# A change to a kernel

A Trainium2 kernel in raw Bass. Each change is traced through the code before it is run; then its result is given, and at the end why.

## The inputs

From the reference program:

~~~python
D_MODEL = 1024
BATCH = 1
SEQ = 128
DEPTH = 1
DEC_BATCH = 1
DEC_SEQ = 1024
PAST_LEN = 128
GRID_W = 64
MLA_HEADS = 4
MLA_NOPE = 128
MLA_ROPE = 64
MLA_QK = MLA_NOPE + MLA_ROPE
MLA_V = 128
Q_RANK = 512
KV_RANK = 256
ROPE_AXIS = MLA_ROPE // 2
ROPE_BASE = 10000.0
Q_BLOCK = 128
RET_HEADS = 4
RET_DK = 128
RET_DV = 128
RET_CHUNK = 128
IN_SIZES = (Q_RANK, KV_RANK, MLA_ROPE, RET_HEADS * RET_DK, RET_HEADS * RET_DK, RET_HEADS * RET_DV, RET_HEADS * RET_DV)
IN_DIM = Q_RANK + KV_RANK + MLA_ROPE + 2 * RET_HEADS * RET_DK + 2 * RET_HEADS * RET_DV
MIX_DIM = MLA_HEADS * MLA_V + RET_HEADS * RET_DV
PEER_HEADS = 8
PEER_QDIM = 256
PEER_HALF = PEER_QDIM // 2
N_KEYS = 128
N_EXPERTS = N_KEYS * N_KEYS
PEER_TOPK = 16
PEER_BLOCK = 128
EPS = 1e-6
kernel_name = "hybrid_mla_retention_peer_diffusion_step"
~~~

The reference program's inputs, by name, type and shape:

~~~text
x_prompt: float32 [1, 128, 1024]
x_sample: float32 [1, 1024, 1024]
c: float32 [1, 1024]
cache_ckv: float32 [1, 1, 128, 256]
cache_krope: float32 [1, 1, 128, 64]
state_ret: float32 [1, 1, 2, 4, 128, 128]
c_ctx: float32 [1024]
w_ada: float32 [1, 1024, 6144]
b_ada: float32 [1, 6144]
norm1_w: float32 [1, 1024]
w_in: float32 [1, 1024, 2880]
q_norm_w: float32 [1, 512]
w_uq: float32 [1, 512, 768]
kv_norm_w: float32 [1, 256]
w_ukv: float32 [1, 256, 1024]
q_head_norm_w: float32 [1, 192]
k_head_norm_w: float32 [1, 192]
ret_decay_logit: float32 [1, 2, 4]
ret_gn_w: float32 [1, 512]
w_out: float32 [1, 1024, 1024]
norm2_w: float32 [1, 1024]
w_pq: float32 [1, 1024, 2048]
sub_keys1: float32 [1, 128, 128]
sub_keys2: float32 [1, 128, 128]
u_table: float32 [1, 16384, 1024]
v_table: float32 [1, 16384, 1024]
~~~

## The kernel

This version passes the check below. Parts that the changes do not touch are left out, as marked.

~~~python
import itertools
import numpy as np
import concourse.bass as bass
from concourse import mybir
from contextlib import ExitStack
F32 = mybir.dt.float32
F32R = mybir.dt.float32r
U16 = mybir.dt.uint16
U32 = mybir.dt.uint32
BF16 = mybir.dt.bfloat16
F16 = mybir.dt.float16
ALU = mybir.AluOpType
ACT = mybir.ActivationFunctionType
AX = mybir.AxisListType
P = 128
D = 1024
KD = D // P
# ... lines 18 to 34 left out
SUMS = sum(n * w for n, w in SUM_ROWS)
# ... lines 36 to 38 left out
SPARSE = 3
# ... lines 40 to 64 left out
def column_constants():
    p = np.arange(P, dtype=np.float32)
    cols = np.stack([p + 1, P - p, P - 1 - p, p, np.full(P, EPS, np.float32), np.full(P, P, np.float32)], 1)
    widths = np.concatenate([np.full(n, w) for n, w in SUM_ROWS])
    starts = np.concatenate([[0], np.cumsum(widths)[:-1]])
    return np.concatenate([cols, np.tile(starts, (P, 1))], 1).astype(np.float32)
def rope_constants():
# ... lines 72 to 76 left out
    for axis, pos in enumerate((t // GRID_W, t % GRID_W)):
        ang = pos.astype(np.float32)[:, None] * freqs
        cos, sin = np.cos(ang).astype(np.float32), np.sin(ang).astype(np.float32)
        at = axis * 2 * nf
        out[1:TILES, :, 0, at:at + 2 * nf] = np.concatenate([cos, cos], 1).reshape(8, P, 2 * nf)
        out[1:TILES, :, 1, at:at + 2 * nf] = np.concatenate([-sin, sin], 1).reshape(8, P, 2 * nf)
    return np.ascontiguousarray(out.transpose(1, 0, 2, 3))
class Links:
    def __init__(self, eng, sem):
        self.eng, self.sem, self.base, self.n = eng, sem, 0, 0
    def at(self, base):
# ... lines 88 to 108 left out
def hold_clock(nc, keep, bank, n):
    for _ in range(n):
        nc.tensor.matmul(bank, keep.ident, keep.grid[:].rearrange("p a c -> p (a c)"), start=True, stop=True)
# ... lines 112 to 114 left out
    def sb(self, name, shape, dt=F32):
        return self.stack.enter_context(self.nc.sbuf_tensor(name, shape, dt))
    def ps(self, name, shape, dt=F32):
        return self.stack.enter_context(self.nc.psum_tensor(name, shape, dt))
def stage_modulation(nc, sem, m, keep, a):
    CHUNKS, ORDER = 12, (1, 0, 4, 3, 2, 5)
# ... lines 121 to 157 left out
    KP = KD // 4
    at = lambda c: ORDER[c // 2] * D + c % 2 * 512
    with nc.Block() as block:
        @block.sync
        def _(sp):
            def load(u):
                wait_count(sp, ada_lo_full, u - DEPTH + 1)
                c, q = divmod(u, QUARTERS)
                sp.dma_start(wada[u % DEPTH][:], wv[:, q * KU:(q + 1) * KU, at(c):at(c) + 512]).then_inc(raw_in[u % DEPTH], 16)
# ... lines 167 to 188 left out
        def _(pool):
            for q in range(4):
                part, raw = slice(q * KP, (q + 1) * KP), keep.w_raw[q % 2]
                pool.wait_ge(keep.w_in_in[q % 2], q // 2 * 16 + 16)
                pool.sem_inc(waited, 1)
                nc.gpsimd.tensor_copy(keep.w_hi[0][:, part, :], raw[:]).then_inc(first_hi, 1)
                pool.wait_ge(first_hi, q + 1)
                nc.gpsimd.tensor_sub(keep.w_lo[0][:, part, :], raw[:], keep.w_hi[0][:, part, :].bitcast(F32)).then_inc(first_split, 1)
# ... lines 197 to 240 left out
        def _(dve):
# ... lines 242 to 269 left out
            def biased(c):
# ... lines 271 to 273 left out
                nc.vector.tensor_add(mrow[c % 3], prow[0:4, c % 2, :], bias[:, at(c):at(c) + 512]).then_inc(rows_done, 1)
# ... lines 275 to 313 left out
        def _(act):
# ... lines 315 to 325 left out
            def squares(t):
                act.wait_ge(x_in[t], 16)
                nc.scalar.activation(hT[:].rearrange("p k c -> p (k c)"), xt[t], ACT.Square, accum_out=st[t][:, 0:1]).then_inc(ss, 1)
                act.wait_ge(ss, t + 1)
                nc.scalar.activation(st[t][:, 1:2], st[t][:, 0:1], ACT.Sqrt, scale=1.0 / D, bias=keep.cols[:, 4:5]).then_inc(rms, 1)
# ... lines 331 to 339 left out
            def gates(c):
                part, half = c // 2 - 4, slice(c % 2 * 512, c % 2 * 512 + 512)
                act.wait_ge(gate_full, c - 7)
                act.wait_ge(xn_full, 2)
                nc.scalar.activation(gate_rows[:, part, half], pgate[0:2, c % 2, :], ACT.Copy).then_inc(gate_kept, 1)
                if c % 2:
                    act.wait_ge(gate_kept, c - 7)
                    act.dma_start(keep.gate_dram[part], gate_rows[:, part]).then_inc(keep.gate_out, 16)
            for u in range(UNITS):
# ... lines 349 to 355 left out
                if u == 7:
                    squares(0)
                    squares(1)
# ... lines 359 to 368 left out
def stage_project(nc, sem, m, keep, a):
    CHUNKS, PARTS = IN_DIM // CHUNK, 4
    KP = KD // PARTS
# ... lines 372 to 406 left out
    with nc.Block() as block:
# ... lines 408 to 442 left out
        def _(pool):
            def split(c, s):
# ... lines 445 to 449 left out
                for q in range(PARTS):
                    part, raw = slice(q * KP, (q + 1) * KP), keep.w_raw[q % 2]
                    pool.wait_ge(keep.w_in_in[q % 2], c * (PARTS // 2 * 16) + (q // 2 * 16 + 16))
                    pool.sem_inc(waited, 1)
                    nc.gpsimd.tensor_copy(w_hi[s][:, part, :], raw[:]).then_inc(whi_full, 1)
                    pool.wait_ge(whi_full, c * PARTS + q + 1)
                    nc.gpsimd.tensor_sub(w_lo[s][:, part, :], raw[:], w_hi[s][:, part, :].bitcast(F32)).then_inc(w_full, 1)
            chunks(pool, split)
        @block.scalar
        def _(act):
            act.sem_inc(z_read, 3)
            def squares(t):
                s = t % 2
                act.wait_ge(x_in[s], t // 2 * 16)
                nc.scalar.activation(h_hi[t][:].rearrange("p k c -> p (k c)"), xt[s][:], ACT.Square, accum_out=st[s][:, 0:1]).then_inc(ss_done, 1)
                act.wait_ge(ss_done, t + 1)
                nc.scalar.activation(st[s][:, 1:2], st[s][:, 0:1], ACT.Sqrt, scale=1.0 / D, bias=keep.cols[:, 4:5]).then_inc(rms_done, 1)
# ... lines 467 to 476 left out
            def evict(c, t):
                act.wait_ge(z_full, (c + 1) * TILES + t + 1)
                bank = pz[t % 3]
                if isinstance(c, int) and c < 2:
                    nc.scalar.activation(keep.z1[:, t, c * CHUNK:(c + 1) * CHUNK], bank[:, 0:CHUNK], ACT.Copy).then_inc(z_read, 1)
                    return
                if isinstance(c, int):
                    nc.scalar.activation(keep.z1[:, t, 2 * CHUNK:Z_ATT], bank[:, 0:CHUNK - CUT], ACT.Copy)
                    wait_count(act, z_out[t % 3], t // 3 * 16)
                    nc.scalar.activation(zs[t % 3][:, 0:CUT], bank[:, CHUNK - CUT:CHUNK], ACT.Copy).then_inc(z_read, 1)
# ... lines 487 to 490 left out
                nc.scalar.activation(zs[t % 3][:], bank[:, 0:CHUNK], ACT.Copy).then_inc(z_read, 1)
# ... lines 492 to 496 left out
            for full in (ss_done, rms_done, mod_full):
                act.sem_inc(full, FIRST)
            squares(FIRST)
            for t in range(TILES):
                if t >= FIRST:
                    if t + 1 < TILES:
                        squares(t + 1)
# ... lines 504 to 517 left out
        def _(dve):
# ... lines 519 to 525 left out
            for full in (rstd_done, xn_full, hi_full, h_full):
                dve.sem_inc(full, FIRST)
# ... lines 528 to 571 left out
def stage_qkv(nc, named, m, keep, a):
# ... lines 573 to 614 left out
    with nc.Block() as block:
# ... lines 616 to 631 left out
        def _(pool):
# ... lines 633 to 651 left out
            for half in keep.q_halves:
                for b, other in enumerate((slice(ROPE, 2 * ROPE), slice(0, ROPE))):
                    last = nc.gpsimd.memset(half[other, 12 + b:16:2].bitcast(F32), 0.0)
# ... lines 655 to 660 left out
        def _(act):
# ... lines 662 to 706 left out
            def key_columns(t):
                cols = slice(t * P, (t + 1) * P)
# ... lines 709 to 718 left out
            def query_rest(t):
# ... lines 720 to 722 left out
                for b, own in enumerate((slice(0, ROPE), slice(ROPE, 2 * ROPE))):
# ... lines 724 to 744 left out
        def _(dve):
# ... lines 746 to 786 left out
            def query_low(t):
# ... lines 788 to 790 left out
                half = keep.q_halves[t % 2]
                nc.vector.tensor_sub(half[:, 4:8], pf[0][:], half[:, 0:4].bitcast(F32)).then_inc(qn_lo_kept, 1)
            def heads(t):
# ... lines 794 to 827 left out
                cols = slice(t * P, (t + 1) * P)
# ... lines 829 to 853 left out
        def _(pe):
# ... lines 855 to 875 left out
            def query(t):
# ... lines 877 to 880 left out
                for b in range(2):
                    cols = slice(b * 2 * QK, (b + 1) * 2 * QK)
# ... lines 883 to 938 left out
def stage_attention(nc, sem, m, keep, a):
# ... lines 940 to 963 left out
    late = lambda n: sum(whole(x) for x in range(n + 1))
# ... lines 965 to 967 left out
    with nc.Block() as block:
# ... lines 969 to 986 left out
        def _(pe):
            def scores(n, cuts):
# ... lines 989 to 995 left out
                for b in cuts:
# ... lines 997 to 999 left out
                    out, at = ps_s[n % 2][:, b, 0:width], first_key(n) * P + b * CUT3
                    keys = slice(at, at + width)
# ... lines 1002 to 1068 left out
        def _(dve):
# ... lines 1070 to 1080 left out
            def scaled(n):
                t, h = order[n]
                dve.wait_ge(rec_done, n + 1)
                dve.wait_ge(o_full, n + 1)
                nc.vector.tensor_scalar(keep.mix[:, t, h * P:(h + 1) * P], ps_o, sst[n % HEADS][:, 3:4], None, ALU.mult).then_inc(o_read, 1)
# ... lines 1086 to 1093 left out
            for n in range(N):
                maxima(n + 2)
                inverse(n)
                scaled(n)
                for p in range(len(pieces) * min(n, ENDS) // ENDS, len(pieces) * min(n + 1, ENDS) // ENDS):
                    turn_keys(p)
def key_pieces():
    done = (IN_DIM // CHUNK - 1) * EARLY_PIECES // 2
    return [(b, part) for b in range(N_KEYS // 4) for part in range(2 if b < done else 0, KD // PIECE)]
def turned_piece(nc, rows, raw):
    return nc.vector.transpose(rows.rearrange("p f k (r e) -> p e k f r", e=4), raw.rearrange("p e k (c f) -> p e k f c", f=4))
def wait_count(eng, sem, count):
    if not isinstance(count, int) or count > 0:
        eng.wait_ge(sem, count)
def stage_retention(nc, sem, m, keep, a):
# ... lines 1109 to 1159 left out
    with nc.Block() as block:
# ... lines 1161 to 1238 left out
        def _(pe):
# ... lines 1240 to 1273 left out
            def result(t):
# ... lines 1275 to 1284 left out
                for h in range(HEADS):
                    v = slice(h * P, (h + 1) * P)
# ... lines 1287 to 1368 left out
        def _(dve):
# ... lines 1370 to 1372 left out
            def chain(n):
# ... lines 1374 to 1376 left out
                for h in range(HEADS):
                    v = slice(h * P, (h + 1) * P)
# ... lines 1379 to 1398 left out
            def state(t):
# ... lines 1400 to 1408 left out
                for h in range(HEADS):
                    v = slice(h * P, (h + 1) * P)
                    last = nc.vector.scalar_tensor_tensor(out=s_f[:, v], in0=s_f[:, v], scalar=keep.cdec[:, h:h + 1],
                                                          in1=bank_s[:, h, :], op0=ALU.mult, op1=ALU.add)
                last.then_inc(sf_next, 1)
            def turn(t):
                if t < 0:
                    masked(0)
                    return
                dve.wait_ge(o_full, t + 1)
                wait_count(dve, var_full, t)
                for h in range(HEADS):
                    last = nc.vector.bn_stats(stats[:, h, :], bank_o[t % BANKS][:, h, :])
                last.then_inc(stats_full, 1)
                state(t)
                masked(t + 1)
                dve.wait_ge(stats_full, t + 1)
                wait_count(dve, on_full, t - 1)
                dve.sem_inc(waited, 1)
                for h in range(HEADS):
                    last = nc.vector.bn_aggr(mv[t % 2][:, h, :], stats[:, h, :])
                last.then_inc(var_full, 1)
                normalised(t - 1)
            def normalised(t):
                if t < 0:
                    return
                dve.wait_ge(std_full, t + 1)
                nc.vector.reciprocal(rs[:, 1, :], rs[:, 0, :]).then_inc(rec_full, 1)
                dve.wait_ge(rec_full, t + 1)
                wait_count(dve, mix_done, t)
                for h in range(HEADS):
                    last = nc.vector.tensor_scalar(on[:, h, :], bank_o[t % BANKS][:, h, :], mv[t % 2][:, h, 0:1], rs[:, 1, h:h + 1], ALU.subtract, ALU.mult)
                last.then_inc(on_full, 1)
                dve.wait_ge(on_full, t + 1)
                dve.wait_ge(sg_full, t * 2 + 2)
                nc.vector.tensor_mul(keep.mix[:, t, HV:2 * HV], on[:].rearrange("p h c -> p (h c)"), sg[t % GATES][:]).then_inc(mix_done, 1)
            order(chain, early, turn)
            normalised(TILES - 1)
            dve.wait_ge(mix_done, TILES)
# ... lines 1448 to 1454 stand in the diff
    sc = keep.mix[:, 2:4].rearrange("p t (g k) -> p (t g) k", k=P)
    xn, hs, mT, x1, small = keep.mix[:, 4], turned_place(5), turned_place(6), keep.mix[:, 7], keep.mix[:, 8]
    st = m.sb("st2", [P, 3])
    wc_lo, hs_hi, hs_lo = m.sb("wc_lo", [P, KD, G // 2, P], F32R), m.sb("hs_hi", [P, KD, P], F32R), m.sb("hs_lo", [P, KD, P], F32R)
    top = small[:, 0:G * TOPK].rearrange("p (g k) -> p g k", g=G)
    idx = m.sb("idx", [P, G, TOPK], U32)
    idxf = m.sb("idxf", [P, G, TOPK], F16)
    best = small[:, G * TOPK:G * TOPK + PAIRS].rearrange("p (h k) -> p h k", h=PEER_HEADS)
    selab = small[:, G * TOPK + PAIRS:G * TOPK + 3 * PAIRS].bitcast(U32).rearrange("p (a h k) -> p a h k", a=2, h=PEER_HEADS)
    sel, column = selab[:, 0], selab[:, 1]
    fifteen, fifteen_full = m.sb("fifteen", [P, 1], U32), sem("fifteen_full")
    mask = m.sb("column_mask", [P, PEER_HEADS, TOPK], U32)
    step1 = m.sb("step1", [P, PEER_HEADS, TOPK], F16)
    selabf = m.sb("sel_abf", [P, 2, PAIRS], F16)
    marks = m.sb("marks", [P, 2, TOPK, PAIRS], F16)
    pairs = small[:, G * TOPK + 3 * PAIRS:G * TOPK + 6 * PAIRS].rearrange("p (a h k) -> p a h k", a=3, h=PEER_HEADS)
    sums = m.sb("sums", [P, 2, PEER_HEADS])
    pT = m.ps("pT2", [P, KD, P])
    po = m.ps("po", [P, 2, 512])
# ... lines 1474 to 1480 stand in the diff
    hs_hi_full, hs_lo_full, wc_hi_full = sem("hs_hi_full"), sem("hs_lo_full"), sem("wc_hi_full")
    cand = whole(sc)[:, 0:PEER_HEADS * SUMS].rearrange("p (h c) -> p h c", h=PEER_HEADS)
    hot = keep.mix[:, 0:2, :].rearrange("p t c -> p (t c)").bitcast(F16).rearrange("p (s c x) -> p s c x", s=2, c=TOPK)
    READ = 3
    RAWS, ROWS, FIRST_PIECES = 3, 2, 9
    pieces = key_pieces()[-LATE_PIECES:]
    turned_at = lambda x: x.rearrange("p (e k c) -> p e k c", e=4, k=PIECE)
    raws = [turned_at(keep.pairsT[:].rearrange("p r t -> p (r t)")[:, i * D:(i + 1) * D]) for i in range(RAWS)]
    rows = [turned_at(marks[:, i].rearrange("p c x -> p (c x)").bitcast(F32)) for i in range(ROWS)]
    uT = a["uT"].rearrange("(m a) p k i -> m (a p) k i", a=4).rearrange("m (x e) k i -> m x e k i", e=4)
    u_rows = keep.u_rows.rearrange("(m x f) (k d) -> m x f k d", x=P, f=4, k=KD)
    piece_of = lambda src, p: src[pieces[p][0]][:, :, pieces[p][1] * PIECE:(pieces[p][1] + 1) * PIECE]
    u_in, row_out = [sem(f"late_keys_in{i}") for i in range(RAWS)], [sem(f"late_keys_out{i}") for i in range(ROWS)]
    turned, marks_full = sem("late_keys_turned"), sem("marks_full")
    sk_in, wp_in = sem("sk_in"), [sem(f"wp_in{i}") for i in range(PLACES)]
    wc_full, wc_read_a, wc_read_d = sem("wc_full"), sem("wc_read_a"), sem("wc_read_d")
    mx_full, mt_full, mT_full, mT_copied, po_full, x_in, x1_full, x1_out, ss, rms, rec, xn_full = (
        sem(x) for x in ("mx_full", "mt_full", "mT_full", "mT_copied", "po_full", "xt2_in", "x1_full", "x1_out", "ss2", "rms2", "rec2", "xn2_full"))
    ht_full, hs_full, h2_out, psc_full, sc_full, dve_t, e_in, e_out, pairs_full, pt_full, pairs_read, gated, idxf_full, step_full, hot_full, picked = (
        sem(x) for x in ("ht_full", "hs_full", "h2_out", "psc_full", "sc_full", "topk_dve", "e_in", "e_out",
                         "pairs_full", "pairsT_full", "pairs_read", "gated", "idxf_full", "step_full", "hot_full", "picked"))
    waited = sem("sort_waited")
    group = slice(DENSE_AT, DENSE_AT + GROUP * P)
    upper_full, lower_full = sem("shares_upper"), sem("shares_lower")
    LINKS, LATE, SPLIT = 20, 6, 4
    psc_half, sc_half = sem("psc_half"), sem("sc_half")
    last_tile = lambda t: isinstance(t, int) and t == TILES - 1
    GT, U_RING, ACT_RING = GROUP * P, 3, 4
    spare = w_out[:].rearrange("p k d -> p (k d)")
    h_late = spare[:, 0:KD * GT].rearrange("p (k t) -> p k t", k=KD)
    u_late = [spare[:, KD * GT + i * D:KD * GT + (i + 1) * D].rearrange("p (k c) -> p k c", k=KD) for i in range(U_RING)]
    act_late = [spare[:, KD * GT + U_RING * D + i * GT:KD * GT + U_RING * D + (i + 1) * GT] for i in range(ACT_RING)]
    h_late_in, u_late_in = sem("h_late_in"), [sem(f"u_late_in{i}") for i in range(U_RING)]
    late_full, late_gelu, late_out = sem("late_full"), sem("late_gelu"), [sem(f"late_out{i}") for i in range(ACT_RING)]
    xv = a["x"].rearrange("(t p) d -> t p d", p=P)
    wpv = a["w_pqT"].rearrange("(g p) d -> g p d", p=P)
    with nc.Block() as block:
        @block.sync
# ... lines 1519 to 1527 stand in the diff
                if not (isinstance(t, int) and t == 0):
                    sp.wait_ge(x1_out, t * 16)
                    sp.wait_ge(xn_full, t)
                    sp.sem_inc(waited, 1)
                    sp.dma_start(x1[:], xv[t]).then_inc(x_in, 16)
                sp.wait_ge(x1_full, t + 1)
                sp.dma_start(keep.x1_dram[t], x1[:]).then_inc(x1_out, 16)
                sp.wait_ge(hs_full, t + 1)
                sp.dma_start(keep.h2_dram[:, :, bass.ds(t * P, P)], hs[:]).then_inc(h2_out, 16)
            tile(0)
            with sp.Fori(1, TILES) as t:
                tile(t)
            sp.wait_ge(x1_out, 16 * TILES)
            sp.wait_ge(po_full, TILES)
            def load_late(i):
                wait_count(sp, late_full, i - U_RING + 1)
                sp.dma_start(u_late[i % U_RING], a["uT"][N_KEYS - AHEAD + i]).then_inc(u_late_in[i % U_RING], 16)
            for i in range(U_RING):
                load_late(i)
            sp.wait_ge(h2_out, 16 * TILES)
            sp.dma_start(h_late, keep.h2_dram[:, :, T - GT:T]).then_inc(h_late_in, 16)
            for i in range(U_RING, AHEAD_SORTED):
                load_late(i)
            for i in range(ACT_RING):
                sp.wait_ge(late_out[i], 16 * len(range(i, AHEAD_SORTED, ACT_RING)))
        def in_turns(eng, columns, scores, before, sort):
            before()
            def turn(t, projects=True, transposes=True, sorts=True):
                columns(t, projects, transposes)
                scores(t)
                if sorts:
                    sort(t - 1)
            turn(0, sorts=False)
            for t in range(1, READ):
                turn(t)
            with eng.Fori(READ, TILES - 2) as t:
                turn(t)
# ... lines 1565 to 1568 left out
        def _(pool):
# ... lines 1570 to 1596 left out
            def lower_h(t):
                pool.wait_ge(hs_hi_full, t + 1)
                nc.gpsimd.tensor_sub(hs_lo[:], hs[:], hs_hi[:].bitcast(F32)).then_inc(hs_lo_full, 1)
# ... lines 1600 to 1643 left out
            nc.gpsimd.tensor_sub(keep.parts[:, 1, 0:GT], keep.rest, keep.parts[:, 0, 0:GT]).then_inc(lower_full, 1)
            pool.wait_ge(lower_full, 1)
        @block.tensor
        def _(pe):
            pe.sem_inc(pt_full, 1)
            def transpose_mix(t):
                if isinstance(t, int) and t < SPILLED:
                    pe.wait_ge(mx_full, t + 1)
                else:
                    pe.wait_ge(mx_in, (t - SPILLED) * 16 + 16)
                rows = keep.mix[:, 0, D // 2:D] if isinstance(t, int) and t == 0 else mx[:]
                if isinstance(t, int) and t == 1:
                    pe.wait_ge(mT_full, 1)
                elif not (isinstance(t, int) and t == 0):
                    pe.wait_ge(hs_full, t - 1)
                    pe.wait_ge(pairs_read, t - 1)
                for k in range(KH):
                    last = nc.tensor.transpose(pT[:, KH + k, :], rows[:, k * P:(k + 1) * P], keep.ident)
                last.then_inc(mt_full, 1)
            def project(t):
                pe.wait_ge(mT_full, t + 1)
                if isinstance(t, int) and t < SPILLED:
                    pe.wait_ge(mT_copied, t + 1)
                else:
                    pe.wait_ge(mT_in, (t - SPILLED) * 16 + 16)
                wait_count(pe, gated, t)
                for half in range(2):
                    for k in range(KD):
                        last = nc.tensor.matmul(po[:, half, :], mT[:, k, :], w_out[:, k, half * 512:(half + 1) * 512], start=k == 0, stop=k == KD - 1)
                last.then_inc(po_full, 1)
            def transpose_h(t):
                pe.wait_ge(xn_full, t + 1)
                pe.wait_ge(mT_full, min(t + 2, TILES) if isinstance(t, int) else t + 2)
                wait_count(pe, pairs_read, t)
                for k in range(KD):
                    last = nc.tensor.transpose(pT[:, k, :], xn[:, k * P:(k + 1) * P], keep.ident)
                last.then_inc(ht_full, 1)
# ... lines 1681 to 1687 stand in the diff
                for b in banks:
                    groups = slice(4 * b - SPLIT_G, 4 * b - SPLIT_G + 4)
                    for k in range(KD):
                        nc.tensor.matmul(psc[:, 4 * b:4 * b + 4, :], hs_hi[:, k, :], wc_hi[:, k, groups, :], start=k == 0, stop=False)
                        nc.tensor.matmul(psc[:, 4 * b:4 * b + 4, :], hs_hi[:, k, :], wc_lo[:, k, groups, :], start=False, stop=False)
                pe.wait_ge(hs_lo_full, t + 1)
                for b in banks:
                    groups = slice(4 * b - SPLIT_G, 4 * b - SPLIT_G + 4)
                    for k in range(KD):
                        last = nc.tensor.matmul(psc[:, 4 * b:4 * b + 4, :], hs_lo[:, k, :], wc_hi[:, k, groups, :], start=False, stop=k == KD - 1)
                return last
            def pairs_to_columns(t):
                pe.wait_ge(pairs_full, t + 1)
                pe.wait_ge(hs_full, min(t + READ + 1, TILES) if isinstance(t, int) else t + (READ + 1))
                pe.wait_ge(pairs_read, t + READ)
                for n in range(3):
                    last = nc.tensor.transpose(pT[:, n, :], pairs[:, n].rearrange("p h k -> p (h k)"), keep.ident)
                last.then_inc(pt_full, 1)
            def before():
                pe.wait_ge(keep.w_out_in, 32)
                transpose_mix(0)
                project(0)
                transpose_mix(1)
# ... lines 1711 to 1717 stand in the diff
                        if before_n >= G:
                            pe.wait_ge(wc_read_d, G // 2 + before_n - G + 1)
                        elif before_n >= 0:
# ... lines 1721 to 1727 stand in the diff
                pe.wait_ge(wc_read_d, G // 2 + G)
            def columns(t, projects, transposes):
                transpose_h(t)
                if projects:
                    project(t + 1)
                if not isinstance(t, int) or t >= READ:
                    pairs_to_columns(t - READ)
                pe.wait_ge(hs_full, t + 1)
                wait_count(pe, sc_full, t)
                half = scores(t, (0, 1))
                if last_tile(t):
                    half.then_inc(psc_half, 1)
                if transposes:
                    transpose_mix(t + 2)
                split_scores(t, (2, 3)).then_inc(psc_full, 1)
            def down_late(i):
                pe.wait_ge(h_late_in, 16)
                pe.wait_ge(u_late_in[i % U_RING], i // U_RING * 16 + 16)
                pe.wait_ge(gated, TILES)
                wait_count(pe, late_gelu, i - 1)
                for k in range(KD):
                    last = nc.tensor.matmul(po[:, i % 2, 0:GT], u_late[i % U_RING][:, k, :], h_late[:, k, :], start=k == 0, stop=k == KD - 1)
                last.then_inc(late_full, 1)
            in_turns(pe, columns, lambda t: None, before, lambda t: None)
            pairs_to_columns(TILES - 3)
            for i in range(0, 5):
                down_late(i)
            pairs_to_columns(TILES - 2)
            for i in range(5, AHEAD_SORTED):
                down_late(i)
            pairs_to_columns(TILES - 1)
        @block.scalar
        def _(act):
            def mix_columns(t):
                act.wait_ge(mt_full, t + 1)
                wait_count(act, po_full, t)
                nc.scalar.activation(mT[:, KH:KD, :], pT[:, KH:KD, :], ACT.Copy).then_inc(mT_full, 1)
            def squares(t):
                act.wait_ge(x1_full, t + 1)
                nc.scalar.activation(xn[:], x1[:], ACT.Square, accum_out=st[:, 0:1]).then_inc(ss, 1)
                act.wait_ge(ss, t + 1)
                nc.scalar.activation(st[:, 1:2], st[:, 0:1], ACT.Sqrt, scale=1.0 / D, bias=keep.cols[:, 4:5]).then_inc(rms, 1)
            def scaled(t):
                act.wait_ge(rec, t + 1)
                nc.scalar.activation(xn[:], x1[:], ACT.Copy, scale=st[:, 2:3]).then_inc(xn_full, 1)
            def modulated(t):
                act.wait_ge(ht_full, t + 1)
                wait_count(act, h2_out, t * 16)
                wait_count(act, psc_full, t)
                c = 0 if isinstance(t, int) and t == 0 else 1
                for k in range(KD):
                    last = nc.scalar.activation(hs[:, k, :], pT[:, k, :], ACT.Identity, scale=keep.mod[:, 2, c, k:k + 1], bias=keep.mod[:, 3, c, k:k + 1])
                last.then_inc(hs_full, 1)
                act.wait_ge(hs_full, t + 1)
                nc.scalar.activation(hs_hi[:], hs[:], ACT.Copy).then_inc(hs_hi_full, 1)
            def keep_scores(t):
                if last_tile(t):
                    act.wait_ge(psc_half, 1)
                    act.wait_ge(e_in, t + 1)
                    nc.scalar.activation(sc[:, 0:G // 2], psc[:, 0:G // 2], ACT.Copy).then_inc(sc_half, 1)
                    act.wait_ge(psc_full, t + 1)
                    nc.scalar.activation(sc[:, G // 2:G], psc[:, G // 2:G], ACT.Copy).then_inc(sc_full, 1)
                    return
                act.wait_ge(psc_full, t + 1)
                wait_count(act, e_in, t + 1)
                nc.scalar.activation(sc[:], psc[:], ACT.Copy).then_inc(sc_full, 1)
            def exps(t):
                act.wait_ge(e_in, t + 2)
                act.wait_ge(pt_full, t + 1)
                nc.scalar.activation(pairs[:, 2], best[:], ACT.Exp).then_inc(e_out, 1)
            def keep_pairs(t):
                act.wait_ge(pt_full, t + 2)
                nc.scalar.activation(keep.pairsT[:, :, bass.ds(t * P, P)], pT[:, 0:3, :], ACT.Copy).then_inc(pairs_read, 1)
# ... lines 1801 to 1812 stand in the diff
                    keep_pairs(t - READ)
                if not isinstance(t, int) or t >= 2:
                    exps(t - 2)
                if isinstance(t, int) and t == 2:
                    act.wait_ge(turned, LATE_PIECES)
                if projects:
                    squares(t + 1)
                if transposes:
                    mix_columns(t + 2)
                if projects:
                    scaled(t + 1)
            act.sem_inc(pairs_read, READ)
            in_turns(act, columns, keep_scores, before, lambda t: None)
            def gelu_late(i):
                act.wait_ge(late_full, i + 1)
                wait_count(act, late_out[i % ACT_RING], i // ACT_RING * 16)
                nc.scalar.activation(act_late[i % ACT_RING], po[:, i % 2, 0:GT], ACT.Gelu).then_inc(late_gelu, 1)
                act.wait_ge(late_gelu, i + 1)
                act.dma_start(keep.act_dram[i], act_late[i % ACT_RING]).then_inc(late_out[i % ACT_RING], 16)
            act.wait_ge(pairs_read, READ + 2 * GROUP)
            act.wait_ge(h2_out, 16 * TILES)
            nc.scalar.activation(keep.index[:, :, 0:GT], keep.pairsT[:, 0:2, group], ACT.Copy)
            nc.scalar.activation(keep.parts[:, 0, 0:GT], keep.pairsT[:, 2, group], ACT.Copy, scale=SHARE_UNIT)
            nc.scalar.activation(keep.rest, keep.pairsT[:, 2, group], ACT.Copy, scale=SHARE_UNIT).then_inc(upper_full, 1)
            keep_pairs(TILES - 3)
            exps(TILES - 2)
            for i in range(0, 5):
                gelu_late(i)
            keep_pairs(TILES - 2)
            gelu_late(5)
            exps(TILES - 1)
            for i in range(6, AHEAD_SORTED):
                gelu_late(i)
            keep_pairs(TILES - 1)
        @block.vector
        def _(dve):
            link = Links(dve, dve_t)
            def gated_rows(t):
# ... lines 1851 to 1854 left out
            def reciprocal_norm(t):
                dve.wait_ge(rms, t + 1)
                nc.vector.reciprocal(st[:, 2:3], st[:, 1:2]).then_inc(rec, 1)
            def first_sort(t):
                if last_tile(t):
                    dve.wait_ge(sc_half, 1)
                    dve.sem_inc(waited, 1)
                    sixteen_best(sc, sc, top, idx, range(0, G // 2))
                    dve.wait_ge(sc_full, t + 1)
                    dve.sem_inc(waited, 1)
                    sixteen_best(sc, sc, top, idx, range(G // 2, G))
                else:
                    dve.wait_ge(sc_full, t + 1)
                    dve.sem_inc(waited, 1)
                    sixteen_best(sc, sc, top, idx, range(G))
                dve.wait_ge(picked, t * 2 + 2)
                nc.vector.tensor_copy(idxf[:], idx[:]).then_inc(idxf_full, 1)
            def second_sort(t, projects):
                t4 = top[:].rearrange("p (h s) k -> p h s k", s=2)
                row = at = 0
                for n, wide in SUM_ROWS:
                    shape = [P, PEER_HEADS, n, wide]
                    last = nc.vector.tensor_tensor(cand[:, :, at:at + n * wide].rearrange("p h (a b) -> p h a b", b=wide), t4[:, :, 0, row:row + n].unsqueeze(3).to_broadcast(shape),
                                                   t4[:, :, 1, 0:wide].unsqueeze(2).to_broadcast(shape), ALU.add)
                    row, at = row + n, at + n * wide
# ... lines 1880 to 1896 left out
            def finish(t):
# ... lines 1898 to 1906 left out
                for half in (8, 4, 2):
                    link(nc.vector.tensor_add(hot[:, :, 0:half], hot[:, :, 0:half], hot[:, :, half:2 * half]))
                link(nc.vector.tensor_add(pairs[:, 0:2].rearrange("p s h k -> p s (h k)"), hot[:, :, 0], hot[:, :, 1]))
                dve.wait_ge(e_out, t + 1)
                link(nc.vector.reduce_sum(sums[:, 0, :], pairs[:, 2], AX.X))
                link(nc.vector.reciprocal(sums[:, 1, :], sums[:, 0, :]))
                nc.vector.tensor_tensor(pairs[:, 2], pairs[:, 2], sums[:, 1, :].unsqueeze(2).to_broadcast([P, PEER_HEADS, TOPK]), ALU.mult).then_inc(pairs_full, 1)
            def sixteen_best(x, rest, values, where, groups):
                for g in groups:
                    last = nc.vector.max(values[:, g, 0:8], x[:, g, :])
                link(last)
                dve.sem_inc(waited, 1)
                for g in groups:
                    nc.vector.max_index(where[:, g, 0:8], values[:, g, 0:8], x[:, g, :])
                for g in groups:
                    last = nc.vector.match_replace(rest[:, g, :], values[:, g, 0:8], x[:, g, :], NEG)
                link(last)
                dve.sem_inc(waited, 1)
                for g in groups:
                    last = nc.vector.max(values[:, g, 8:16], rest[:, g, :])
                link(last)
                dve.sem_inc(waited, 1)
                for g in groups:
                    last = nc.vector.max_index(where[:, g, 8:16], values[:, g, 8:16], rest[:, g, :])
                link(last)
            def sort(t, projects=True):
                first = isinstance(t, int) and t == 0
                link.at(0 if first else t * LINKS - LATE)
                first_sort(t)
                if not first:
                    finish(t - 1)
                second_sort(t, projects)
                if projects:
                    reciprocal_norm(t + 2)
                weights(t)
                assert link.n == LINKS - (LATE if first else 0) + (SPLIT if last_tile(t) else 0), link.n
            def turn_keys(p):
                dve.wait_ge(u_in[p % RAWS], p // RAWS * 16 + 16)
                wait_count(dve, row_out[p % ROWS], p // ROWS * 16)
                turned_piece(nc, rows[p % ROWS], raws[p % RAWS]).then_inc(turned, 1)
# ... lines 1947 to 1961 stand in the diff
                turn_keys(p)
            gated_rows(1)
            reciprocal_norm(1)
            for p in range(FIRST_PIECES, LATE_PIECES):
                turn_keys(p)
            dve.wait_ge(mx_full, 2)
            dve.wait_ge(keep.mix_last, 16 * (TILES - KEPT))
            sort(0)
            with dve.Fori(1, TILES - 2) as t:
                sort(t)
            sort(TILES - 2, False)
            sort(TILES - 1, False)
            link.at(TILES * LINKS - LATE + SPLIT)
            finish(TILES - 1)
class WeightSteps:
    B, IN = 4, 2
    SETS = B // IN
    STEPS = GROUP * P // B
    PER_BLOCK = BLOCK // B
    LEAD = 2
    def __init__(self, nc, sem, m, keep, iota):
        B = self.B
        self.nc, self.keep = nc, keep
        self.hot_i = [m.sb(f"hot_i{i}", [P, self.SETS, N_KEYS, self.IN], F16) for i in range(2)]
        self.hot_j = [m.sb(f"hot_j{i}", [P, self.SETS, N_KEYS, self.IN], F16) for i in range(2)]
        self.hot_w = [[m.sb(f"hot_w{i}{k}", [P, self.SETS, N_KEYS, self.IN], F16) for k in range(2)] for i in range(2)]
        self.iota = iota.rearrange("p (k b) -> p k b", b=self.IN)
        self.wt = m.sb("wt", [P, 2, N_KEYS, BLOCK])
        self.iota_full, self.equal_full, self.hot_full, self.pw_full, self.pw_read, self.wt_free, self.stored, self.stored_next = (
            sem("weights_" + x) for x in ("iota_full", "equal_full", "hot_full", "pw_full", "pw_read", "wt_free", "stored", "stored_next"))
    def keys(self, dve):
        src = self.keep.grid[:, C_IOTA, :].unsqueeze(2).to_broadcast([P, N_KEYS, self.IN])
        self.nc.vector.tensor_copy(self.iota, src).then_inc(self.iota_full, 1)
        dve.wait_ge(self.iota_full, 1)
    def vector(self, dve, n, s):
        nc, keep = self.nc, self.keep
        shape = [P, self.SETS, N_KEYS, self.IN]
        column = lambda x: x[:, bass.ds(n * self.B, self.B)].rearrange("p (c b) -> p c b", b=self.IN).unsqueeze(2).to_broadcast(shape)
# ... lines 2000 to 2025 left out
def stage_experts(nc, sem, m, keep, a):
# ... lines 2027 to 2048 left out
    hs = [x1[s].rearrange("p (k c) -> p k c", k=KD) for s in range(SPARSE)]
    later, later_tokens = slice(GT, GROUPS * GT), slice(DENSE_AT + GT, T)
# ... lines 2051 to 2060 left out
    COLS_BEHIND, UV_BEHIND = (2, 4, 6), (7, 9, 11, 13)
    COLS_AT, SPLITS_AT, ROUNDED_AT = (17, 25, 34), (40, 48, 56, 64), (70, 75, 80, 85)
    HALVES_AT = (7, 11)
    H_PARTS = [slice(2 * i, 2 * i + 2) for i in range(len(ROUNDED_AT))]
    H_BEHIND, ROWS_BEHIND = 11, 15
    W_BEHIND = (slice(0, 8), 18), (slice(8, 16), 19), (slice(16, 20), 20), (slice(20, 24), BLOCKS)
# ... lines 2067 to 2143 left out
        last = J // 2 - 1 - (AHEAD // 2 + 1 if g == GROUPS - 1 else 0)
# ... lines 2145 to 2150 left out
    with nc.Block() as block:
        @block.sync
        def _(sp):
# ... lines 2154 to 2171 left out
            for g in range(GROUPS):
                def first():
                    if g == 0:
                        asked = 1
                        for b in range(BLOCKS):
                            w.store(sp, b, w.stored)
                            if b in COLS_BEHIND:
                                s = COLS_BEHIND.index(b)
                                sp.dma_start(hs[s], keep.h2_dram[:, :, s * P:(s + 1) * P]).then_inc(cols_in[s], 16)
                            elif b in UV_BEHIND:
                                s, part = divmod(UV_BEHIND.index(b), 2)
                                if part == 0:
# ... lines 2184 to 2195 left out
            for i in range(GROUP):
                for full, cols in ((left_full, slice(0, 512)), (right_full, slice(512, D))):
                    sp.wait_ge(full, i + 1)
# ... lines 2199 to 2204 left out
        def _(act):
# ... lines 2206 to 2210 left out
            def halves_of_later(part):
                if part == 0:
# ... lines 2213 to 2219 left out
            def rounded_h(part):
                act.wait_ge(h_in, 16 * (H_PARTS.index(part) + 1))
                nc.scalar.activation(h_hi[:, part, :], h_lo[:, part, :].bitcast(F32), ACT.Copy).then_inc(h_hi_full, 1)
# ... lines 2223 to 2265 left out
            for n in range(w.STEPS):
# ... lines 2267 to 2271 left out
                if n in SPLITS_AT:
                    at = SPLITS_AT.index(n)
                    (split, split_v)[at % 2](at // 2, at // 2, at // 2)
# ... lines 2275 to 2289 left out
        def _(pool):
# ... lines 2291 to 2296 left out
            def gather(g, j, paced=lambda s: None):
                n = g * J + j
                for s in range(SPARSE):
                    paced(s)
                    wait_count(pool, rows_used, (n - SLOTS) * SPARSE + s + 1)
                    at = bass.IndirectOffsetOnAxis(ap=keep.experts[:, s, j:j + 1].bitcast(U32), axis=0)
                    pool.indirect_dma_start(rows[s][n % SLOTS][:], None, (keep.u_rows, v_rows)[g], at).then_inc(rows_in[s][n % SLOTS], 16)
# ... lines 2304 to 2310 left out
            for i, part in enumerate(H_PARTS):
                pool.wait_ge(w.stored, 16 * (H_BEHIND + i))
                wait_count(pool, h_in, 16 * i)
                pool.dma_start(h_lo[:, part, :].bitcast(F32), keep.h2_dram[:, part, DENSE_AT:DENSE_AT + GT]).then_inc(h_in, 16)
# ... lines 2315 to 2362 left out
        def _(dve):
# ... lines 2364 to 2412 left out
            def dot(part):
                j, s = divmod(part, SPARSE)
# ... lines 2415 to 2418 left out
            def weighted_sum(part):
                j, s = divmod(part, SPARSE)
# ... lines 2421 to 2446 left out
            for g in range(GROUPS):
                def rest(j):
# ... lines 2449 to 2451 left out
                    if early_v(g * J + j + 2):
                        split_v(g * J + j + 2, j % 2)
                        remainder(*behind)
                        for part in parts:
                            sparse(part)
# ... lines 2457 to 2460 left out
                    for part in parts:
                        sparse(part)
                        if part == parts[0]:
# ... lines 2464 to 2491 left out
            for i in range(GROUP):
                dve.wait_ge(x1_in[i], 16 * GROUPS)
                for half in range(2):
                    dve.wait_ge(y_tile, ((GROUPS - 1) * GROUP + i) * 2 + half + 1)
                    cols = slice(half * 512, (half + 1) * 512)
                    nc.vector.tensor_mul(y[i][:, cols], p_y[i][:, half, :], gate[:, 1, cols]).then_inc((y_left, y_right)[half], 1)
# ... lines 2498 to 2500 left out
        def _(pe):
# ... lines 2502 to 2509 left out
            def token_rows(s):
                pe.wait_ge(cols_in[s], 16)
                wait_count(pe, cols_read, s)
                for k in range(KD):
                    last = nc.tensor.transpose(p_h[:, k * P:(k + 1) * P], hs[s][:, k, :], keep.ident)
# ... lines 2515 to 2535 left out
            for g in range(GROUPS):
# ... lines 2537 to 2548 left out
                def up(n, j, s):
# ... lines 2550 to 2558 left out
                    def product(i, part, vv, begin, stop):
                        for half in range(2):
                            last = nc.tensor.matmul(p_y[i][:, half, :], part[s][:, i * P:(i + 1) * P], vv[:, half * 512:(half + 1) * 512],
                                                    start=begin, stop=stop)
                        return last
                    if end:
                        pe.wait_ge(glo_full, n + 1)
                        for i in range(GROUP):
                            for half in range(2):
                                cols = slice(half * 512, (half + 1) * 512)
                                for part, vv in ((g_hi, hi), (g_hi, lo), (g_lo, hi)):
                                    last = nc.tensor.matmul(p_y[i][:, half, :], part[s][:, i * P:(i + 1) * P], vv[:, cols], start=False, stop=part is g_lo)
# ... lines 2571 to 2702 left out
~~~

## The check

Each version is built for the chip and then run in the instruction-level simulator with its race detector on. The run must end, and the outputs must be finite and agree with the reference within bounds. A version can fail by a data race, a semaphore race, a deadlock, NaN or inf, wrong values, a read of memory that it has not written, or a refusal by the build. The simulator fills memory that was never written with NaN and refuses most reads of bytes that still belong to an earlier tile.

## Change 1, to the kernel above

~~~diff
--- before.py
+++ after.py
@@ -1448,7 +1448,7 @@
 def stage_scores(nc, sem, m, keep, a):
     G = 2 * PEER_HEADS
     w_out = keep.w_out
-    wc, wc_hi = m.sb("wc", [P, KD, G // 2, P]), m.sb("wc_hi", [P, KD, G // 2, P], F32R)
+    wc, wc_hi = m.sb("wc", [P, G // 2, KD, P]), m.sb("wc_hi", [P, KD, G // 2, P], F32R)
     KH = KD // 2
     mx = m.sb("mx", [P, D // 2])
     turned_place = lambda t: keep.mix[:, t].rearrange("p (k c) -> p k c", k=KD)
@@ -1474,7 +1474,13 @@
     psc = m.ps("psc", [P, G, P])
     whole = lambda x: x[:].rearrange("p a k -> p (a k)")
     wp = [whole(sc)[:, 0:D], whole(sc)[:, D:2 * D], whole(hs), small]
+    AHEAD_PLACES = 4
+    wp[2:2] = [wc[:, 4 + i].rearrange("p k c -> p (k c)") for i in range(AHEAD_PLACES)]
     PLACES = len(wp)
+    lasting = [0, 1, *range(2 + AHEAD_PLACES, PLACES)]
+    wp_place = lambda g: g if g < PLACES else lasting[(g - PLACES) % len(lasting)]
+    wp_uses = lambda g: sum(wp_place(x) == wp_place(g) for x in range(g + 1))
+    wp_before = lambda g: max(x for x in range(g) if wp_place(x) == wp_place(g))
     skT = whole(idx).bitcast(F32).rearrange("p (a k) -> p a k", a=2)
     SPLIT_G = G // 2
     mx_in, mT_in = sem("mx_in"), sem("mT_in")
@@ -1519,9 +1525,10 @@
         def _(sp):
             sp.dma_start(skT, a["keysT"]).then_inc(sk_in, 16)
             for g in range(G):
-                wait_count(sp, wc_full, 2 * (g - PLACES + 1))
-                sp.dma_start(wp[g % PLACES], wpv[g]).then_inc(wp_in[g % PLACES], 16)
-                if g == 1:
+                if g >= PLACES:
+                    sp.wait_ge(wc_full, 2 * wp_before(g) + 2)
+                sp.dma_start(wp[wp_place(g)], wpv[g]).then_inc(wp_in[wp_place(g)], 16)
+                if g == 1 + AHEAD_PLACES:
                     sp.wait_ge(keep.mix_last, 16 * (TILES - KEPT))
                     sp.dma_start(x1[:], xv[0]).then_inc(x_in, 16)
             def tile(t):
@@ -1681,7 +1688,7 @@
             def scores(t, banks):
                 for b in banks:
                     for k in range(KD):
-                        last = nc.tensor.matmul(psc[:, 4 * b:4 * b + 4, :], hs[:, k, :], wc[:, k, 4 * b:4 * b + 4, :], start=k == 0, stop=k == KD - 1)
+                        last = nc.tensor.matmul(psc[:, 4 * b:4 * b + 4, :], hs[:, k, :], wc[:, 4 * b:4 * b + 4, k, :], start=k == 0, stop=k == KD - 1)
                 return last
             def split_scores(t, banks):
                 pe.wait_ge(hs_hi_full, t + 1)
@@ -1711,7 +1718,7 @@
                 pe.wait_ge(sk_in, 16)
                 n = 0
                 for g in range(G):
-                    pe.wait_ge(wp_in[g % PLACES], 16 * (g // PLACES + 1))
+                    pe.wait_ge(wp_in[wp_place(g)], 16 * wp_uses(g))
                     for half in range(2):
                         bank = psc[:, 4 * (n % 4):4 * (n % 4) + 4, :]
                         before_n = n - 4
@@ -1721,7 +1728,7 @@
                             pe.wait_ge(wc_read_a if n % 2 == 0 else wc_read_d, before_n // 2 + 1)
                         for k in range(4):
                             at = (half * 4 + k) * P
-                            last = nc.tensor.matmul(bank[:, k, :], wp[g % PLACES][:, at:at + P], skT[:, g % 2, :], start=True, stop=True)
+                            last = nc.tensor.matmul(bank[:, k, :], wp[wp_place(g)][:, at:at + P], skT[:, g % 2, :], start=True, stop=True)
                         last.then_inc(wc_full, 1)
                         n += 1
                 pe.wait_ge(wc_read_a, G // 2)
@@ -1801,12 +1808,15 @@
             def before():
                 mix_columns(0)
                 mix_columns(1)
-                squares(0)
-                scaled(0)
                 for n in [*range(0, G, 2), *range(G, 2 * G)]:
                     act.wait_ge(wc_full, n + 1)
-                    whole_or_hi, full = (wc, wc_read_a) if n < G else (wc_hi, wc_hi_full)
-                    nc.scalar.activation(whole_or_hi[:, (n % 2) * 4:(n % 2) * 4 + 4, n // 2 % SPLIT_G, :], psc[:, 4 * (n % 4):4 * (n % 4) + 4, :], ACT.Copy).then_inc(full, 1)
+                    part, g = slice((n % 2) * 4, (n % 2) * 4 + 4), n // 2 % SPLIT_G
+                    out, full = (wc[:, g, part, :], wc_read_a) if n < G else (wc_hi[:, part, g, :], wc_hi_full)
+                    nc.scalar.activation(out, psc[:, 4 * (n % 4):4 * (n % 4) + 4, :], ACT.Copy).then_inc(full, 1)
+                    if n == 4:
+                        squares(0)
+                    if n == 8:
+                        scaled(0)
             def columns(t, projects, transposes):
                 modulated(t)
                 if not isinstance(t, int) or t >= READ:
@@ -1947,15 +1957,16 @@
             nc.vector.memset(fifteen[:], TOPK - 1).then_inc(fifteen_full, 1)
             dve.wait_ge(fifteen_full, 1)
             gated_rows(0)
-            reciprocal_norm(0)
             for n in [*range(1, G, 2), *range(G, 2 * G)]:
                 bank, half, g = psc[:, 4 * (n % 4):4 * (n % 4) + 4, :], (n % 2) * 4, n // 2
                 if n < G:
                     dve.wait_ge(wc_full, n + 1)
-                    nc.vector.tensor_copy(wc[:, half:half + 4, g, :], bank).then_inc(wc_read_d, 1)
+                    nc.vector.tensor_copy(wc[:, g, half:half + 4, :], bank).then_inc(wc_read_d, 1)
                 else:
                     dve.wait_ge(wc_hi_full, n - G + 1)
                     nc.vector.tensor_sub(wc_lo[:, half:half + 4, g - SPLIT_G, :], bank, wc_hi[:, half:half + 4, g - SPLIT_G, :].bitcast(F32)).then_inc(wc_read_d, 1)
+                if n == 5:
+                    reciprocal_norm(0)
                 if n % 6 == 5:
                     turn_keys(n // 6)
             for p in range(2 * G // 6, FIRST_PIECES):
~~~

### Trace

1. The diff, hunk by hunk.
- `wc` becomes `[P, G // 2, KD, P]`, same bytes. `wc_hi` and `wc_lo` keep their layout.
- `wp` gains four places, `wc[:, 4]` to `wc[:, 7]`. `PLACES` goes from 4 to 8, and `wp_in` from 4 to 8 semaphores. New helpers are `lasting`, `wp_place`, `wp_uses` and `wp_before`.
- SP: new wait for place reuse, new destination and semaphore. The `mix_last` wait and `x1` load move from g == 1 to g == 5.
- PE `scores`: moving operand `wc[:, 4 * b:4 * b + 4, k, :]`.
- PE weight product: new wait and stationary operand.
- ACT `before`: new output view. `squares(0)` comes after n = 4, `scaled(0)` after n = 8.
- DVE: new `wc` view. `reciprocal_norm(0)` comes after n = 5.

2. Place table. `wp` is [sc low, sc high, wc4, wc5, wc6, wc7, hs, small], and `lasting` = [0, 1, 6, 7]. For g = 0..7 the place is g. Then g = 8, 9, 10, 11 give 0, 1, 6, 7, and g = 12..15 give 0, 1, 6, 7 again. Each new entry is a `[P, 1024]` fp32 view of 8 × 128 contiguous elements, the same shape as the others, so `wp[...][:, at:at + P]` reaches at = 896 and ends at 1024. As an SBUF fp32 operand it is legal for TensorE and as a DMA target.

3. Does SP overwrite a place too early? The wait is `wc_full >= 2 * wp_before(g) + 2`. For g = 8: before 0, wait 2. g = 9: 4. g = 10: before 6, wait 14. g = 11: 16. g = 12: before 8, wait 18. g = 15: before 11, wait 24. PE increments `wc_full` on the last matmul of each half, twice per g, so 2g + 2 means both halves of g have completed. The Trainium skill's TensorE page states that MATMULs complete in program order, so the earlier matmuls are done too. Places 2 to 5 are loaded once only.

4. Do PE's waits match? `wp_uses(8)` = 2, wait 32 on `wp_in[0]`. `wp_uses(12)` = 3, wait 48. `wp_uses(10)` = 2 and `wp_uses(14)` = 3 on place 6. For g = 2..5 the wait is 16. Could two DMAs in flight share one semaphore and fill its count early? g = 8 is issued only after `wc_full >= 2`, which PE reaches after its wait of 16 on `wp_in[0]`; later reuses repeat this. The DMA page's warning on shared semaphores is met by that chain.

5. The riskiest alias is raw weights in `wc[:, 4..7]`, which the evictions also fill. `wc[:, 4]` holds g = 2, read by products n = 4 and 5. It is overwritten by ACT at n = 8 (`act.wait_ge(wc_full, 9)`) and by DVE at n = 9 (`wc_full >= 10`). Both exceed 6, so the reads are over.
- `wc[:, 5]` holds g = 3, n = 6, 7; overwritten at n = 10, 11 after 11 and 12.
- `wc[:, 6]` holds g = 4, n = 8, 9; overwritten at n = 12, 13 after 13 and 14.
- `wc[:, 7]` holds g = 5, n = 10, 11; overwritten at n = 14, 15 after 15 and 16, above the needed 12.
The load's own write is ordered ahead, since PE waited for `wp_in` before reading. Evictions n = 0..7 write `wc[:, 0..3]`, which are no places. The old layout with k outermost would have let every eviction cut across these views; the transposed shape is what separates them.

6. Are all `wc` accesses converted? ACT writes `wc[:, g, part, :]` for n = 0, 2, .., 14: g = 0..7, part 0:4. DVE writes `wc[:, g, half:half + 4, :]` with half = 4 for n = 1, 3, .., 15. Together they fill g 0..7 and k 0..7. `scores` runs with banks 0 and 1, reading groups 0:4 and 4:8 at a fixed k, shape `[P, 4, 128]` with a group step of 1024 elements. That is 512 output columns, one bank, in the order of `psc[:, 4 * b:4 * b + 4, :]`. For n = 16 and 31, ACT's `g` = 0 and 7 index `wc_hi[:, part, g, :]`, as in the old expression. PE waits `wc_read_a >= 8` and `wc_read_d >= 24` before scores, so no raw weight remains visible there.

7. `mix` rows. hs is mix row 5 and small is row 8; row 7 is x1. Earlier, the loads into hs and small (old g = 2, 3) followed the `mix_last` wait at g == 1. Are they still behind it? SP now issues g = 0, 1 into sc, g = 2..5 into `wc`, then `if g == 1 + AHEAD_PLACES` waits, then x1 and g = 6, 7. The four loads ahead of the wait touch no further `mix` row. x1 stays behind it.

8. Could the earlier DMA write into `wc` meet traffic of the previous stage on the same addresses? The previous stage's closing lines are partly left out. What prints is that `mix_last` concerns `keep.mix`, and that SP already loads `skT`, in the stage buffer `idx`, with no wait at block entry. Nothing printed shows an outstanding DMA on that memory; this remains unproved.

9. Is there a cycle from the moved norm? ACT does `mix_columns(0)`, `mix_columns(1)`, n = 0, 2, 4, `squares(0)`, n = 6, 8, `scaled(0)`, n = 10. DVE does `gated_rows(0)`, n = 1, 3, 5, `reciprocal_norm(0)`, `turn_keys(0)`, n = 7.
- PE n = 4 needs `wc_read_a >= 1`; n = 5 needs `wc_read_d >= 1`; n = 7 needs `wc_read_d >= 2`, given by DVE n = 3; n = 8 needs `wc_read_a >= 3`, given by ACT n = 4.
- `squares(0)` needs `x1_full >= 1`, raised by GpSimd behind DVE's `gated_rows(0)`; the part of `gated_rows` that would show its waits is left out, but it stays first on DVE. Its x1 load needs only `mix_last`, with no `wc_full` wait on SP before it.
- `reciprocal_norm(0)` needs `rms >= 1`, from `squares(0)` before ACT n = 6. `scaled(0)` needs `rec >= 1`, given after DVE n = 5, whose `wc_full >= 6` does not depend on ACT n = 6.
- n = 9 needs `wc_read_d >= 3`, from DVE n = 5, ahead of the reciprocal.
Every wait points backward, so there is no cycle.

10. Consumers of the moved results. `transpose_h(0)` waits `xn_full >= 1` after PE's `before`. SP's `tile(1)` waits `xn_full >= 1` before reloading x1. `squares(0)` before `scaled(0)` keeps the `ss`, `rms`, `rec` order at one incrementer each. `n == 4` and `n == 8` each occur once in ACT's list, `n == 5` once in DVE's. The norm touches only x1, xn and st, no PSUM bank.

11. Resources. SBUF does not grow. Semaphores grow by 4; the total in use cannot be formed from the printed lines.

12. Weighing. The riskiest new access is the load into `wc[:, 4..7]` beside the evictions, closed by `act.wait_ge(wc_full, n + 1)` and `dve.wait_ge(wc_full, n + 1)` with n at least 8, four products after the read. The residual risks are left-out lines: traffic on the stage's fresh memory and the semaphore total. The forecast is a pass.

Verdict before the run: it passes the check (chance of passing: 87 in 100).

### Result

The version passed the check. It also gave the right result on a Trainium2 chip.

## Why change 1 passed

A near version failed with a data race:

~~~text
RaceCondition: Single-core race (core 0)
WRITE(wc) without proper synchronization with prior op WRITE(wc) which is DVE instruction #847, but this WRITE is only synchronized with DVE instructions through #846.
Prior Instruction I-9577 : DVE TensorCopy wait:S[wc_full]>=6 out=[dt.float32@wc_set+2560:[[8192, 128], [1, 512]]] in=[dt.float32@psc_set+512:[[2048, 128], [1, 512]]]  update:S[wc_read_d]++1
Current Instruction I-9290 : ACT Activation wait:S[wc_full]>=9 out=[dt.float32@wc_set+512:[[8192, 128], [1024, 4], [1, 128]]] in=[dt.float32@psc_set:[[2048, 128], [1, 512]], 0, 1, 0] func=ActivationFunctionType.Copy  update:S[wc_read_a]++1
~~~

From that version to this one:

~~~diff
--- before.py
+++ after.py
@@ -1809,10 +1809,13 @@
                 mix_columns(0)
                 mix_columns(1)
-                squares(0)
-                scaled(0)
                 for n in [*range(0, G, 2), *range(G, 2 * G)]:
                     act.wait_ge(wc_full, n + 1)
-                    whole_or_hi, full = (wc, wc_read_a) if n < G else (wc_hi, wc_hi_full)
-                    nc.scalar.activation(whole_or_hi[:, (n % 2) * 4:(n % 2) * 4 + 4, n // 2 % SPLIT_G, :], psc[:, 4 * (n % 4):4 * (n % 4) + 4, :], ACT.Copy).then_inc(full, 1)
+                    part, g = slice((n % 2) * 4, (n % 2) * 4 + 4), n // 2 % SPLIT_G
+                    out, full = (wc[:, g, part, :], wc_read_a) if n < G else (wc_hi[:, part, g, :], wc_hi_full)
+                    nc.scalar.activation(out, psc[:, 4 * (n % 4):4 * (n % 4) + 4, :], ACT.Copy).then_inc(full, 1)
+                    if n == 4:
+                        squares(0)
+                    if n == 8:
+                        scaled(0)
             def columns(t, projects, transposes):
                 modulated(t)
@@ -1955,5 +1958,4 @@
             dve.wait_ge(fifteen_full, 1)
             gated_rows(0)
-            reciprocal_norm(0)
             for n in [*range(1, G, 2), *range(G, 2 * G)]:
                 bank, half, g = psc[:, 4 * (n % 4):4 * (n % 4) + 4, :], (n % 2) * 4, n // 2
@@ -1964,4 +1966,6 @@
                     dve.wait_ge(wc_hi_full, n - G + 1)
                     nc.vector.tensor_sub(wc_lo[:, half:half + 4, g - SPLIT_G, :], bank, wc_hi[:, half:half + 4, g - SPLIT_G, :].bitcast(F32)).then_inc(wc_read_d, 1)
+                if n == 5:
+                    reciprocal_norm(0)
                 if n % 6 == 5:
                     turn_keys(n // 6)
~~~

The easiest place to break is that `wc` receives evictions from two engines and also lends `wc[:, 4]` to `wc[:, 7]` to raw weights. In this version ACT writes `wc[:, g, part, :]` and DVE writes `wc[:, g, half:half + 4, :]`. ACT holds k 0:4 and DVE k 4:8 of each group, so no order between them is needed.

Raw weights in `wc[:, 4]` are read by products 4 and 5. Group 4 is evicted at n = 8 and 9, behind `wc_full` 9 and 10. `wc[:, 5]` to `wc[:, 7]` follow the same spacing.

The near version kept ACT's old index over the new shape. At n = 8 it wrote `wc[:, 0:4, 4, :]`: offset 512, step 1024, four runs of 128, as the message prints. Its third run starts at 512 + 2 * 1024 = 2560, where DVE's n = 5 copy (`wc_full` >= 6) begins its 512 elements.

Of the evictions, product 8 waits only for `wc_read_a` >= 3. Product 7 waited for `wc_read_d` >= 2, which covers DVE n = 3. DVE n = 5 is first awaited by product 9. The rule, from the message and the code, is that overlapping writes by two engines need a wait between them.

The trace in hindsight. The forecast was right. Steps 5 and 6 decided it: the former closes raw weights against evictions, the latter shows both engines' new views.

Step 5 errs in "would have let every eviction cut across these views". With k outermost, `wc[:, 4]` to `wc[:, 7]` are k 4:8, which only DVE's eight evictions write; ACT's eight write k 0:4.

Step 9 errs in "it stays first on DVE": `nc.vector.memset(fifteen[:], TOPK - 1)` and its wait precede `gated_rows(0)`. The absence of a cycle is unaffected.

Step 10 errs in "touches only x1, xn and st": `squares` also reads `keep.cols[:, 4:5]` as its bias. That is a read outside PSUM, so the step's point about PSUM banks stands.

Steps 8, 9 and 11 rested on left-out lines: earlier traffic on the stage's memory, the waits of `gated_rows`, and the semaphore total. The pass settles all three for the simulator and build, and the chip run gave the right result.

To carry over. When a shared buffer's dimensions are reordered, convert each engine's index and expand the writes to offset and step. A stale index can still fit the shape while crossing another engine's region that nothing orders.
